# First-chunk product order for the projection stages: ordering between PE writes and the DVE reads of the transposed activations in PSUM

A Trainium2 kernel in raw Bass, reviewed for correctness before it was run.

## The reference

~~~python
import math
import jax, jax.numpy as jnp
from jax import lax
import numpy as np
D_MODEL = 1024
BATCH = 1
SEQ = 256
DEPTH = 2
N_MIXERS = 2
D_FF = 2816
HG_HEADS = 8
HG_KEY = D_MODEL // HG_HEADS
HG_VAL = D_MODEL // HG_HEADS
HG_CHUNK = 64
FOX_HEADS = 16
FOX_HEAD_DIM = D_MODEL // FOX_HEADS
Q_BLOCK = 128
N_HG_LAYERS = (DEPTH + 1) // 2
N_FOX_LAYERS = DEPTH // 2
EPS = 1e-6
MASK_VALUE = -1e30
MIN_GATE = 1e-30
def rmsnorm(x, g):
    x32 = x.astype(jnp.float32)
    y = x32 * lax.rsqrt(jnp.mean(x32 * x32, axis=-1, keepdims=True) + EPS)
    return (y * g.astype(jnp.float32)).astype(x.dtype)
def swiglu(h, w_in, w_out):
    gate, up = jnp.split(h @ w_in, 2, axis=-1)
    return (jax.nn.silu(gate) * up) @ w_out
def hgrn2_mixer(h, w_in, lb, out_norm_g, w_out):
    B, T, _ = h.shape
    C = HG_CHUNK
    n = T // C
    q, z_f, i, g = jnp.split(h @ w_in, 4, axis=-1)
    z32 = z_f.astype(jnp.float32)
    lb = lb.astype(jnp.float32)
    f = lb + (1.0 - lb) * jax.nn.sigmoid(z32)
    log_f = jnp.log(jnp.maximum(f, MIN_GATE))
    k = (1.0 - lb) * jax.nn.sigmoid(-z32)
    q = jax.nn.silu(q.astype(jnp.float32))
    v = i.astype(jnp.float32)
    def to_chunks(a, d):
        return a.reshape(B, n, C, HG_HEADS, d).transpose(1, 0, 3, 2, 4)
    qc, kc, lfc = to_chunks(q, HG_KEY), to_chunks(k, HG_KEY), to_chunks(log_f, HG_KEY)
    vc = to_chunks(v, HG_VAL)
    causal = jnp.tril(jnp.ones((C, C), dtype=bool))[:, :, None]
    def step(S, inp):
        qb, kb, vb, lb_c = inp
        b = jnp.cumsum(lb_c, axis=2)
        o_inter = jnp.einsum('bhtk,bhkv->bhtv', qb * jnp.exp(b), S)
        diff = b[:, :, :, None, :] - b[:, :, None, :, :]
        decay = jnp.where(causal, jnp.exp(jnp.where(causal, diff, 0.0)), 0.0)
        scores = jnp.einsum('bhtk,bhtsk,bhsk->bhts', qb, decay, kb)
        o_intra = jnp.einsum('bhts,bhsv->bhtv', scores, vb)
        b_last = b[:, :, -1:, :]
        k_dec = kb * jnp.exp(b_last - b)
        S_new = jnp.exp(b_last[:, :, 0, :])[..., None] * S + jnp.einsum('bhsk,bhsv->bhkv', k_dec, vb)
        return S_new, o_inter + o_intra
    S0 = jnp.zeros((B, HG_HEADS, HG_KEY, HG_VAL), jnp.float32)
    _, o = lax.scan(step, S0, (qc, kc, vc, lfc))
    o = o.transpose(1, 0, 3, 2, 4).reshape(B, T, HG_HEADS, HG_VAL)
    o = rmsnorm(o, out_norm_g).reshape(B, T, D_MODEL)
    o = o * jax.nn.silu(g.astype(jnp.float32))
    return o.astype(h.dtype) @ w_out
def fox_mixer(h, w_in, b_f, q_norm_g, k_norm_g, w_out):
    B, T, _ = h.shape
    H, Dh = FOX_HEADS, FOX_HEAD_DIM
    nb = T // Q_BLOCK
    D = D_MODEL
    proj = h @ w_in
    q, k, v, g, z_f = jnp.split(proj, [D, 2 * D, 3 * D, 4 * D], axis=-1)
    q = rmsnorm(q.reshape(B, T, H, Dh), q_norm_g).transpose(0, 2, 1, 3)
    k = rmsnorm(k.reshape(B, T, H, Dh), k_norm_g).transpose(0, 2, 1, 3)
    v = v.reshape(B, T, H, Dh).transpose(0, 2, 1, 3)
    log_f = jax.nn.log_sigmoid(z_f.astype(jnp.float32) + b_f.astype(jnp.float32))
    c = jnp.cumsum(log_f, axis=1).transpose(0, 2, 1)
    qb = q.reshape(B, H, nb, Q_BLOCK, Dh).transpose(2, 0, 1, 3, 4)
    cq = c.reshape(B, H, nb, Q_BLOCK).transpose(2, 0, 1, 3)
    scale = 1.0 / math.sqrt(Dh)
    key_pos = jnp.arange(T)
    def block(args):
        qi, cqi, start = args
        s = jnp.einsum('bhqd,bhkd->bhqk', qi, k).astype(jnp.float32) * scale
        s = s + cqi[..., None] - c[:, :, None, :]
        qpos = start + jnp.arange(Q_BLOCK)
        s = jnp.where(key_pos[None, :] <= qpos[:, None], s, MASK_VALUE)
        p = jax.nn.softmax(s, axis=-1)
        return jnp.einsum('bhqk,bhkd->bhqd', p.astype(v.dtype), v)
    o = lax.map(block, (qb, cq, jnp.arange(nb) * Q_BLOCK))
    o = o.transpose(1, 0, 3, 2, 4).reshape(B, T, D)
    o = o * jax.nn.sigmoid(g)
    return o @ w_out
def first_inputs(seed: int = 0) -> dict:
    key = jax.random.key(seed)
    ks = jax.random.split(key, 16)
    f32 = jnp.float32
    D = D_MODEL
    def w(k, shape, fan_in):
        return jax.random.normal(k, shape, f32) * (fan_in ** -0.5)
    return {
        "x": jax.random.normal(ks[0], (BATCH, SEQ, D), f32),
        "norm_g": 1.0 + 0.05 * jax.random.normal(ks[1], (DEPTH, 3, D), f32),
        "ffn_w_in": w(ks[2], (DEPTH, 2, D, 2 * D_FF), D),
        "ffn_w_out": w(ks[3], (DEPTH, 2, D_FF, D), D_FF),
        "hg_w_in": w(ks[4], (N_HG_LAYERS, D, 4 * D), D),
        "hg_lb_logits": 0.5 * jax.random.normal(ks[5], (N_HG_LAYERS, HG_HEADS * HG_KEY), f32),
        "hg_out_norm_g": 1.0 + 0.05 * jax.random.normal(ks[6], (N_HG_LAYERS, HG_VAL), f32),
        "hg_w_out": w(ks[7], (N_HG_LAYERS, D, D), D),
        "fox_w_in": w(ks[8], (N_FOX_LAYERS, D, 4 * D + FOX_HEADS), D),
        "fox_b_f": 2.0 + 0.5 * jax.random.normal(ks[9], (N_FOX_LAYERS, FOX_HEADS), f32),
        "fox_q_norm_g": 1.0 + 0.05 * jax.random.normal(ks[10], (N_FOX_LAYERS, FOX_HEAD_DIM), f32),
        "fox_k_norm_g": 1.0 + 0.05 * jax.random.normal(ks[11], (N_FOX_LAYERS, FOX_HEAD_DIM), f32),
        "fox_w_out": w(ks[12], (N_FOX_LAYERS, D, D), D),
    }
def first_block(x, norm_g, ffn_w_in, ffn_w_out, hg_w_in, hg_lb_logits, hg_out_norm_g, hg_w_out,
              fox_w_in, fox_b_f, fox_q_norm_g, fox_k_norm_g, fox_w_out):
    p = jax.nn.softmax(hg_lb_logits.astype(jnp.float32), axis=0)
    lbs = jnp.cumsum(p, axis=0) - p[0]
    for layer in range(DEPTH):
        j = layer // N_MIXERS
        x = x + 0.5 * swiglu(rmsnorm(x, norm_g[layer, 0]), ffn_w_in[layer, 0], ffn_w_out[layer, 0])
        hn = rmsnorm(x, norm_g[layer, 1])
        if layer % N_MIXERS == 0:
            x = x + hgrn2_mixer(hn, hg_w_in[j], lbs[j], hg_out_norm_g[j], hg_w_out[j])
        else:
            x = x + fox_mixer(hn, fox_w_in[j], fox_b_f[j], fox_q_norm_g[j], fox_k_norm_g[j], fox_w_out[j])
        x = x + 0.5 * swiglu(rmsnorm(x, norm_g[layer, 2]), ffn_w_in[layer, 1], ffn_w_out[layer, 1])
    return x
DEPTH_2 = 1
CHUNK = 64
SB_HEADS = 8
SB_HEAD_DIM = 64
SB_WIDTH = SB_HEADS * SB_HEAD_DIM
DA_HEADS = 4
DA_HEAD_DIM = 64
DA_V_DIM = 2 * DA_HEAD_DIM
DA_QK_WIDTH = DA_HEADS * 2 * DA_HEAD_DIM
DA_V_WIDTH = DA_HEADS * DA_V_DIM
N_SUB = 3
NEG = -1e30
IN_SIZES = (SB_WIDTH, SB_WIDTH, SB_WIDTH, DA_QK_WIDTH, DA_QK_WIDTH, DA_V_WIDTH, D_MODEL, D_MODEL)
IN_WIDTH = sum(IN_SIZES)
IN_SPLITS = tuple(int(v) for v in np.cumsum(IN_SIZES)[:-1])
def rms_norm(x, g):
    x32 = x.astype(jnp.float32)
    y = x32 * lax.rsqrt(jnp.mean(x32 * x32, axis=-1, keepdims=True) + EPS)
    return (y * g.astype(jnp.float32)).astype(x.dtype)
def swiglu_2(u, w_gate, w_up, w_down):
    return (jax.nn.silu(u @ w_gate) * (u @ w_up)) @ w_down
def to_blocks(t):
    b, h, s, d = t.shape
    return t.reshape(b, h, s // Q_BLOCK, Q_BLOCK, d).transpose(2, 0, 1, 3, 4)
def from_blocks(t):
    nb, b, h, qb, d = t.shape
    return t.transpose(1, 2, 0, 3, 4).reshape(b, h, nb * qb, d)
def stick_breaking_attention(q, k, v):
    s_len = q.shape[2]
    scale = 1.0 / math.sqrt(q.shape[-1])
    spos = jnp.arange(s_len)
    tpos = spos.reshape(s_len // Q_BLOCK, Q_BLOCK)
    def block(args):
        qi, ti = args
        z = jnp.einsum('bhqd,bhkd->bhqk', qi, k).astype(jnp.float32) * scale
        before = spos[None, :] < ti[:, None]
        log_fail = jnp.where(before, jax.nn.log_sigmoid(-z), 0.0)
        later = lax.cumsum(log_fail, axis=3, reverse=True) - log_fail
        w = jnp.where(before, jnp.exp(jax.nn.log_sigmoid(z) + later), 0.0)
        return jnp.einsum('bhqk,bhkd->bhqd', w.astype(v.dtype), v)
    return from_blocks(lax.map(block, (to_blocks(q), tpos)))
def differential_attention(q1, q2, k1, k2, v, lam):
    s_len = q1.shape[2]
    n_heads = q1.shape[1]
    scale = 1.0 / math.sqrt(q1.shape[-1])
    slopes = jnp.asarray(2.0 ** (-8.0 * (np.arange(n_heads) + 1) / n_heads), dtype=jnp.float32)
    spos = jnp.arange(s_len)
    tpos = spos.reshape(s_len // Q_BLOCK, Q_BLOCK)
    def block(args):
        qi1, qi2, ti = args
        allowed = (spos[None, :] // CHUNK) <= (ti[:, None] // CHUNK)
        dist = jnp.abs(ti[:, None] - spos[None, :]).astype(jnp.float32)
        bias = -slopes[:, None, None] * dist
        s1 = jnp.einsum('bhqd,bhkd->bhqk', qi1, k1).astype(jnp.float32) * scale + bias
        s2 = jnp.einsum('bhqd,bhkd->bhqk', qi2, k2).astype(jnp.float32) * scale + bias
        p = (jax.nn.softmax(jnp.where(allowed, s1, NEG), axis=-1)
             - lam * jax.nn.softmax(jnp.where(allowed, s2, NEG), axis=-1))
        return jnp.einsum('bhqk,bhkd->bhqd', p.astype(v.dtype), v)
    return from_blocks(lax.map(block, (to_blocks(q1), to_blocks(q2), tpos)))
def token_mixer(u, w_in, lq1, lk1, lq2, lk2, subln, w_branch_sb, w_branch_da, w_out, lambda_init):
    b, s, _ = u.shape
    proj = u @ w_in
    qa, ka, va, qd, kd, vd, ga, gd = jnp.split(proj, IN_SPLITS, axis=-1)
    def heads(t, h):
        return t.reshape(b, s, h, -1).transpose(0, 2, 1, 3)
    ya = stick_breaking_attention(heads(qa, SB_HEADS), heads(ka, SB_HEADS), heads(va, SB_HEADS))
    ya = ya.transpose(0, 2, 1, 3).reshape(b, s, SB_WIDTH)
    qd = qd.reshape(b, s, DA_HEADS, 2, DA_HEAD_DIM).transpose(0, 2, 3, 1, 4)
    kd = kd.reshape(b, s, DA_HEADS, 2, DA_HEAD_DIM).transpose(0, 2, 3, 1, 4)
    f32 = jnp.float32
    lam = (jnp.exp(jnp.sum(lq1.astype(f32) * lk1.astype(f32)))
           - jnp.exp(jnp.sum(lq2.astype(f32) * lk2.astype(f32))) + lambda_init)
    yd = differential_attention(qd[:, :, 0], qd[:, :, 1], kd[:, :, 0], kd[:, :, 1],
                                heads(vd, DA_HEADS), lam)
    yd = rms_norm(yd, subln) * (1.0 - lambda_init)
    yd = yd.transpose(0, 2, 1, 3).reshape(b, s, DA_V_WIDTH)
    merged = jax.nn.sigmoid(ga) * (ya @ w_branch_sb) + jax.nn.sigmoid(gd) * (yd @ w_branch_da)
    return merged @ w_out
def second_inputs(seed: int = 0) -> dict:
    key = jax.random.key(seed)
    ks = jax.random.split(key, 24)
    f32 = jnp.float32
    def dense(k, shape, fan_in):
        return jax.random.normal(k, shape, f32) * fan_in ** -0.5
    L, D, F = DEPTH_2, D_MODEL, D_FF
    return {
        "x": jax.random.normal(ks[0], (BATCH, SEQ, D), f32),
        "c": jax.random.normal(ks[1], (BATCH, D), f32),
        "w_ada": dense(ks[2], (L, D, N_SUB * 3 * D), D),
        "b_ada": 0.01 * jax.random.normal(ks[3], (L, N_SUB * 3 * D), f32),
        "norm_pre": 1.0 + 0.05 * jax.random.normal(ks[4], (L, N_SUB, D), f32),
        "norm_post": 1.0 + 0.05 * jax.random.normal(ks[5], (L, N_SUB, D), f32),
        "ffn1_w_gate": dense(ks[6], (L, D, F), D),
        "ffn1_w_up": dense(ks[7], (L, D, F), D),
        "ffn1_w_down": dense(ks[8], (L, F, D), F),
        "w_in": dense(ks[9], (L, D, IN_WIDTH), D),
        "da_lambda_q1": 0.1 * jax.random.normal(ks[10], (L, DA_HEAD_DIM), f32),
        "da_lambda_k1": 0.1 * jax.random.normal(ks[11], (L, DA_HEAD_DIM), f32),
        "da_lambda_q2": 0.1 * jax.random.normal(ks[12], (L, DA_HEAD_DIM), f32),
        "da_lambda_k2": 0.1 * jax.random.normal(ks[13], (L, DA_HEAD_DIM), f32),
        "da_subln": 1.0 + 0.05 * jax.random.normal(ks[14], (L, DA_V_DIM), f32),
        "w_branch_sb": dense(ks[15], (L, SB_WIDTH, D), SB_WIDTH),
        "w_branch_da": dense(ks[16], (L, DA_V_WIDTH, D), DA_V_WIDTH),
        "w_out": dense(ks[17], (L, D, D), D),
        "ffn2_w_gate": dense(ks[18], (L, D, F), D),
        "ffn2_w_up": dense(ks[19], (L, D, F), D),
        "ffn2_w_down": dense(ks[20], (L, F, D), F),
    }
def second_block(x, c, w_ada, b_ada, norm_pre, norm_post, ffn1_w_gate, ffn1_w_up, ffn1_w_down,
              w_in, da_lambda_q1, da_lambda_k1, da_lambda_q2, da_lambda_k2, da_subln,
              w_branch_sb, w_branch_da, w_out, ffn2_w_gate, ffn2_w_up, ffn2_w_down):
    b = x.shape[0]
    h = x
    for l in range(DEPTH_2):
        lambda_init = 0.8 - 0.6 * math.exp(-0.3 * l)
        mod = (jax.nn.silu(c) @ w_ada[l] + b_ada[l]).reshape(b, N_SUB, 3, D_MODEL)
        def sublayer(h, i, fn, resid_w):
            shift = mod[:, i, 0, None, :]
            scale = mod[:, i, 1, None, :]
            gate = mod[:, i, 2, None, :]
            u = rms_norm(h, norm_pre[l, i]) * (1.0 + scale) + shift
            return h + resid_w * gate * rms_norm(fn(u), norm_post[l, i])
        h = sublayer(h, 0, lambda u: swiglu_2(u, ffn1_w_gate[l], ffn1_w_up[l], ffn1_w_down[l]), 0.5)
        h = sublayer(h, 1, lambda u: token_mixer(u, w_in[l], da_lambda_q1[l], da_lambda_k1[l],
                                                 da_lambda_q2[l], da_lambda_k2[l], da_subln[l],
                                                 w_branch_sb[l], w_branch_da[l], w_out[l],
                                                 lambda_init), 1.0)
        h = sublayer(h, 2, lambda u: swiglu_2(u, ffn2_w_gate[l], ffn2_w_up[l], ffn2_w_down[l]), 0.5)
    return h
def setup_inputs(seed=0):
    out = dict(first_inputs(seed))
    for name, value in second_inputs(seed + 1).items():
        if name != "x":
            out[name + "_2"] = value
    return out
def reference(
    x, norm_g, ffn_w_in, ffn_w_out, hg_w_in, hg_lb_logits, hg_out_norm_g, hg_w_out, fox_w_in,
    fox_b_f, fox_q_norm_g, fox_k_norm_g, fox_w_out, c_2, w_ada_2, b_ada_2, norm_pre_2,
    norm_post_2, ffn1_w_gate_2, ffn1_w_up_2, ffn1_w_down_2, w_in_2, da_lambda_q1_2,
    da_lambda_k1_2, da_lambda_q2_2, da_lambda_k2_2, da_subln_2, w_branch_sb_2, w_branch_da_2,
    w_out_2, ffn2_w_gate_2, ffn2_w_up_2, ffn2_w_down_2,
):
    x = first_block(
        x, norm_g, ffn_w_in, ffn_w_out, hg_w_in, hg_lb_logits, hg_out_norm_g, hg_w_out,
        fox_w_in, fox_b_f, fox_q_norm_g, fox_k_norm_g, fox_w_out,
    )
    return second_block(
        x, c_2, w_ada_2, b_ada_2, norm_pre_2, norm_post_2, ffn1_w_gate_2, ffn1_w_up_2,
        ffn1_w_down_2, w_in_2, da_lambda_q1_2, da_lambda_k1_2, da_lambda_q2_2, da_lambda_k2_2,
        da_subln_2, w_branch_sb_2, w_branch_da_2, w_out_2, ffn2_w_gate_2, ffn2_w_up_2,
        ffn2_w_down_2,
    )
_drawn_inputs = setup_inputs
def setup_inputs(seed=0):
    import zlib
    import numpy as np
    out = dict(_drawn_inputs(seed))
    spreads = {}
    factors = {'fox_q_norm_g': 7.245,
     'fox_k_norm_g': 8.0,
     'b_ada_2': 4.715,
     'da_lambda_q1_2': 40.574,
     'da_lambda_k1_2': 64.0,
     'da_lambda_q2_2': 2.96,
     'da_subln_2': 12.908}
    for name, (base, spread) in spreads.items():
        noise = np.random.default_rng([zlib.crc32(name.encode()), seed]).standard_normal(out[name].shape)
        drawn = base * np.exp(spread * noise) if base else spread * noise
        out[name] = __import__('jax').numpy.asarray(drawn.astype(out[name].dtype))
    for name, factor in factors.items():
        out[name] = (out[name] * factor).astype(out[name].dtype)
    return out
~~~

## The kernel before

This version failed with a data race:

~~~text
PsumBankConflict: PSUM bank conflict (core 0): PE WRITE(ps) and the earlier DVE READ(ps) both use PSUM bank 0, partitions 0-31, and nothing orders them: the earlier instruction is DVE instruction #116 and engine PE is only synchronized with DVE instructions through #109. Two engines may not access one 2048-byte PSUM bank within the same 32-partition quadrant at the same time, reads included and whether or not their bytes overlap (here partitions 0-127 on DVE and 0-127 on PE): the bank is one single-ported RAM per partition and the hardware does not arbitrate. On trn2 the NEFF runs to completion and NRT reports TRAINIUM_NC_ERROR_TYPE_PSUM_COLLISION (NRT_EXEC_COMPLETED_WITH_ERR, code 1004), a colliding read can return corrupted data and a colliding Activation or DVE write is mostly dropped; measured for every pairing of a PE write, an Activation read or write and a DVE read or write in one block, clean across quadrants and across banks. Order the two with a semaphore wait, or put them on different banks. (neuron-cc's scheduler fences such pairs, in a pass concourse does not run; Tile serializes the accesses to each PSUM bank.)
[cut]
~~~

Parts that the change does not touch are left out, as marked.

~~~python
import math
from contextlib import ExitStack
import numpy as np
import concourse.bass as bass
import concourse.mybir as mybir
from concourse.alu_op_type import AluOpType as ALU
F32 = mybir.dt.float32
F32R = mybir.dt.float32r
U8 = mybir.dt.uint8
ACT = mybir.ActivationFunctionType
AX_X = mybir.AxisListType.X
P = 128
T = 256
TILES = T // P
D = 1024
KD = D // P
F = 2816
FC = 256
NF = F // FC
COLS = 512
HALF = D // COLS
SLOT = 4 * COLS
SLOTS = 4
EPS = 1e-6
HG_H = 8
FOX_H, FOX_D = 16, 64
SB_H, SB_D = 8, 64
DA_H, DA_D, DA_V = 4, 64, 128
CHUNK = 64
LAMBDA_INIT = 0.8 - 0.6 * math.exp(-0.3 * 0)
NEG = -1e30
MIN_GATE = 1e-30
LN_LOW = 2.0 ** -40
LN_SCALE = 2.0 ** 64
RESID = (0.5, 1.0, 0.5)
ADA_W = 3 * D
ADA_U = 128
ADA_N = ADA_W // ADA_U
FOX_IN = 4 * D + FOX_H
TM_IN = 5120
UP_BANK, HT_BANK, SMALL_BANK = 4, 6, 7
CONSTS = ("ident", "ones", "cum", "neg_suffix", "neg_ones", "before", "before_add", "no_mask", "causal_add")
LEVELS = (0, 1, 2, 4, 8, 16, 32, 64)
LEVEL_AT = (0,) + tuple(P + (P // 2) * n for n in range(len(LEVELS)))
HG_ORDER = (1, 0, 2, 3)
# ... lines 46 to 69 left out
class Stage:
    def __init__(self, kind, chunks, filled, seen, name, turned=None, norm=None):
        self.kind, self.chunks, self.filled = kind, chunks, tuple(filled)
        self.ffn, self.kept = seen["ffn"], seen["kept"]
        self.result = seen["result"]
        self.name, self.turned, self.norm = name, turned, norm
def plan():
    filled, stages = [0] * SLOTS, []
    seen = {"ffn": 0, "kept": 0, "result": 0}
    def add(kind, chunks, **more):
        stages.append(Stage(kind, chunks, filled, seen, **more))
        if kind == "ffn":
            for s, n in enumerate((chunks - 1, chunks, chunks - 1, 2)):
                filled[s] += n
            seen["ffn"] += 1
        else:
            for s in range(SLOTS):
                filled[s] += 1 if kind == "branch" else chunks // 2
            if kind == "in":
                seen["kept"] += chunks - 2
        if kind in ("ffn", "out"):
            seen["result"] += 1
    add("ffn", NF, name="ffn", turned=0, norm=0)
    add("in", 8, name="hg_in", turned=1, norm=1)
    add("out", 2, name="hg_out", turned=2)
    add("ffn", NF, name="ffn", turned=3, norm=2)
    add("ffn", NF, name="ffn", turned=4, norm=3)
    add("in", 8, name="fox_in", turned=5, norm=4)
    add("out", 2, name="fox_out", turned=6)
    add("ffn", NF, name="ffn", turned=7, norm=5)
    add("ffn", NF, name="ffn", turned=8, norm=6)
    add("in", 10, name="tm_in", turned=9, norm=7)
    add("branch", 4, name="branch")
    add("out", 2, name="tm_out", turned=10)
    add("ffn", NF, name="ffn", turned=11, norm=8)
    return stages
class InOrder:
# ... lines 107 to 118 left out
def build(nc, a, out):
# ... lines 120 to 122 left out
    with ctx:
        def sb(name, shape, dtype=F32):
            return ctx.enter_context(nc.sbuf_tensor(name, shape, dtype))
        def sem(name):
            return ctx.enter_context(nc.semaphore(name))
# ... lines 128 to 152 left out
        ps = ctx.enter_context(nc.psum_tensor("ps", [P, 8, COLS], F32))
        C = {n: consts[:, i * P:(i + 1) * P] for i, n in enumerate(CONSTS)}
        causal_wide = consts[:, 7 * P:9 * P]
        ident = C["ident"]
        ROWS_A = 116
# ... lines 158 to 242 left out
        src_ready = sem("src_ready")
        turned = sem("turned")
        actT_hi_ready, actT_ready = sem("actT_hi_ready"), sem("actT_ready")
        up0_done = sem("up0_done")
        gate_ready, hidden_ready = sem("gate_ready"), sem("hidden_ready")
# ... lines 248 to 272 left out
            "tm_turned", "tm_q_ready", "tm_k_ready", "bias_loaded"))
        sb_z, sb_sp, sb_soft, sb_sum, sb_arg, sb_w, sb_y, ya_hi, ya_ready = (sem(n) for n in (
            "sb_z", "sb_sp", "sb_soft", "sb_sum", "sb_arg", "sb_w", "sb_y", "ya_hi", "ya_ready"))
        da_scored, da_max, da_exp, da_p, da_pT, da_pT_ready, da_y = (sem(n) for n in (
            "da_scored", "da_max", "da_exp", "da_p", "da_pT", "da_pT_ready", "da_y"))
        yd_sq, yd_mean, yd_std, yd_normed, yd_turned, yd_hi, yd_ready, tm_gates = (sem(n) for n in (
            "yd_sq", "yd_mean", "yd_std", "yd_normed", "yd_turned", "yd_hi", "yd_ready", "tm_gates"))
        tm_gd_kept = sem("tm_gd_kept")
        stored = sem("stored")
        def tiled(w):
            return w.rearrange("(k p) n -> p k n", p=P)
        ffn_w = []
        for layer, i in ((0, 0), (0, 1), (1, 0), (1, 1)):
            w_in = tiled(a["ffn_w_in"][layer, i])
            ffn_w.append((w_in[:, :, 0:F], w_in[:, :, F:2 * F], a["ffn_w_out"][layer, i]))
        for i in (1, 2):
            ffn_w.append((tiled(a[f"ffn{i}_w_gate_2"][0]), tiled(a[f"ffn{i}_w_up_2"][0]), a[f"ffn{i}_w_down_2"][0]))
        proj_w = {"hg_in": tiled(a["hg_w_in"][0]), "hg_out": tiled(a["hg_w_out"][0]),
                  "fox_in": tiled(a["fox_w_in"][0]), "fox_out": tiled(a["fox_w_out"][0]),
                  "tm_in": tiled(a["w_in_2"][0]), "tm_out": tiled(a["w_out_2"][0])}
        branch_w = [tiled(a["w_branch_sb_2"][0]), tiled(a["w_branch_da_2"][0])]
        w_ada = tiled(a["w_ada_2"][0])
        def acc(half, t):
            return ps[:, HALF * t + half, :]
        def turned_bank(b):
            return ps[:, b, :].rearrange("p (k t) -> p k t", k=4), slice(4 * (b % 2), 4 * (b % 2) + 4), \
                slice((b // 2) * P, (b // 2 + 1) * P)
        def result_done(engine, st, t):
            if t == 0:
                engine.wait_ge(result0_done, st.result + 1)
            else:
                engine.wait_ge(split_used[3], st.filled[3] + (2 if st.kind == "ffn" else 1))
        def first_slot(st, c):
            if isinstance(c, int) and c < 2:
                return ((0, st.filled[0]), (3, st.filled[3]))[c]
            return 0, st.filled[0] + c - 1
        following = {id(st): nxt for st, nxt in zip(stages, stages[1:] + [None])}
        def fox_head(g, hh):
            return 8 * (g // 2) + 2 * hh + g % 2
        block = ctx.enter_context(nc.Block())
        @block.sync
        def _(sp):
            def free(s, n):
                if positive(n):
                    sp.wait_ge(lo_ready[s], n)
            def up_weights(st, c):
                w_gate, w_up, _ = ffn_w[st.ffn]
                for half, (s, n) in enumerate((first_slot(st, c), (1, st.filled[1] + c))):
                    free(s, n)
                    to = raw[:, s, :].rearrange("p (k n) -> p k n", k=4)
                    ks = slice(4 * half, 4 * half + 4)
                    nc.sync.dma_start(to[:, :, 0:FC], w_gate[:, ks, bass.ds(c * FC, FC)]).then_inc(raw_loaded[s], 16)
                    nc.sync.dma_start(to[:, :, FC:COLS], w_up[:, ks, bass.ds(c * FC, FC)]).then_inc(raw_loaded[s], 16)
            def down_weights(st, c, s, fills):
                free(s, st.filled[s] + fills)
                rows = ffn_w[st.ffn][2].rearrange("(c k p) n -> p c k n", p=P, k=2)[:, bass.ds(c, 1), :, :]
                to = raw[:, s:s + 1, :].rearrange("p c (k n) -> p c k n", k=2)
                for k in range(2):
                    nc.sync.dma_start(to[:, :, k, :], rows[:, :, k, :]).then_inc(raw_loaded[s], 16)
            def proj_pair(st, i):
                for s in range(SLOTS):
                    c, k = 2 * (HG_ORDER[i] if st.name == "hg_in" else i) + s // 2, 4 * (s % 2)
                    free(s, st.filled[s] + i)
                    to = raw[:, s, :].rearrange("p (k n) -> p k n", k=4)
                    for part in range(2):
                        ks = slice(k + 2 * part, k + 2 * part + 2)
                        nc.sync.dma_start(to[:, 2 * part:2 * part + 2, :],
                                          proj_w[st.name][:, ks, bass.ds(c * COLS, COLS)]).then_inc(raw_loaded[s], 16)
            def load_x(t):
                nc.sync.dma_start(x[:, t, :], a["x"][0, t * P:(t + 1) * P, :]).then_inc(x_loaded[t], 16)
            load_x(0)
            for st in stages:
                if st.kind == "ffn":
                    up_weights(st, 0)
                    if st.norm == 0:
                        load_x(1)
                    up_weights(st, 1)
                    down_weights(st, 0, 2, 0)
                    up_weights(st, 2)
                    with sp.Fori(1, NF - 2) as c:
                        down_weights(st, c, 2, c)
                        up_weights(st, c + 2)
                    down_weights(st, NF - 2, 2, NF - 2)
                    down_weights(st, NF - 1, 3, 1)
                elif st.kind == "branch":
                    for s in range(SLOTS):
                        free(s, st.filled[s])
                        to = raw[:, s, :].rearrange("p (k n) -> p k n", k=4)
                        n = slice(COLS * (s // 2), COLS * (s // 2) + COLS)
                        for part in range(2):
                            ks = slice(2 * part, 2 * part + 2)
                            nc.sync.dma_start(to[:, ks, :], branch_w[s % 2][:, ks, n]).then_inc(raw_loaded[s], 16)
                else:
                    proj_pair(st, 0)
                    if st.name == "hg_in":
                        for i in range(1, st.chunks // 2):
                            proj_pair(st, i)
                    elif st.chunks > 2:
                        with sp.Fori(1, st.chunks // 2) as i:
                            proj_pair(st, i)
            for t in range(TILES):
                sp.wait_ge(x_ready, 2 * 8 + t + 1)
                nc.sync.dma_start(out[0, t * P:(t + 1) * P, :], x[:, t, :]).then_inc(stored, 16)
            sp.wait_ge(stored, 32)
        @block.gpsimd
        def _(pool):
            step = InOrder(pool, pool_step)
            nc.gpsimd.memset(eps_col, EPS).then_inc(eps_ready, 1)
            def split_lo(s, n):
                pool.wait_ge(hi_ready[s], n + 1)
                nc.gpsimd.tensor_tensor(w_lo[:, s, :], raw[:, s, :], w_hi[:, s, :].bitcast(F32), ALU.subtract)\
                    .then_inc(lo_ready[s], 1)
            def split_gate_weights(st):
                for s in (2, 3):
                    split_lo(s, st.filled[s] + st.chunks // 2 - 1)
            pool.wait_ge(levels_loaded, 16)
            pool.wait_ge(hT_turned, NF + 1)
            nc.gpsimd.tensor_copy(levels, levels_raw).then_inc(levels_ready, 1)
            pool.wait_ge(levels_ready, 1)
            nc.gpsimd.memset(hg_sc_flat, 0.0).then_inc(hg_zeroed, 1)
            pool.wait_ge(turned, 4 * (by_name["hg_out"].turned + 1))
            pool.wait_ge(c_ready, 1)
            def ada_load(piece, u, s):
                nc.gpsimd.dma_start(ada_raw[:, s, :, :], w_ada[:, :, bass.ds(piece * ADA_W + u * ADA_U, ADA_U)])\
                    .then_inc(ada_loaded[s], 16)
            def ada_unit(piece, i, s):
                u = 2 * i + s
                n = piece * ADA_N + u
                r = ada_raw[:, s, :, :]
                pool.wait_ge(ada_loaded[s], 16 * (piece * (ADA_N // 2) + i + 1))
                nc.gpsimd.tensor_tensor(r, r, c_silu[:, :].unsqueeze(2).to_broadcast([P, KD, ADA_U]), ALU.mult)\
                    .then_inc(ada_scaled, 1)
                pool.wait_ge(ada_scaled, n + 1)
                nc.gpsimd.tensor_tensor(r[:, 0:4, :], r[:, 0:4, :], r[:, 4:8, :], ALU.add).then_inc(ada_by4, 1)
                pool.wait_ge(ada_by4, n + 1)
                nc.gpsimd.tensor_tensor(r[:, 0:2, :], r[:, 0:2, :], r[:, 2:4, :], ALU.add).then_inc(ada_by2, 1)
                pool.wait_ge(ada_by2, n + 1)
                nc.gpsimd.tensor_tensor(ada_acc[:, bass.ds(u * ADA_U, ADA_U)], r[:, 0, :], r[:, 1, :], ALU.add)\
                    .then_inc(ada_summed, 1)
                pool.wait_ge(ada_summed, n + 1)
            for piece in range(3):
                if piece:
                    pool.wait_ge(ada_reduced, piece)
                for s in range(2):
                    ada_load(piece, s, s)
                if piece == 2:
                    split_gate_weights(by_name["fox_in"])
                with pool.Fori(0, ADA_N // 2 - 1) as i:
                    for s in range(2):
                        ada_unit(piece, i, s)
                        ada_load(piece, 2 * i + 2 + s, s)
                for s in range(2):
                    ada_unit(piece, ADA_N // 2 - 1, s)
            pool.wait_ge(ada_reduced, 3)
            nc.gpsimd.dma_start(tm_bias.rearrange("p h n -> p (h n)"), a["da_bias"]).then_inc(bias_loaded, 16)
            split_gate_weights(by_name["tm_in"])
            for s in (0, 2, 1, 3):
                split_lo(s, by_name["branch"].filled[s])
            for s in (0, 1):
                split_lo(s, by_name["tm_out"].filled[s])
        @block.tensor
        def _(pe):
            def three(to, hi, lo, whi, wlo, start, stop):
                nc.tensor.matmul(to, hi, whi, start=start, stop=False, skip_group_check=True)
                nc.tensor.matmul(to, hi, wlo, start=False, stop=False, skip_group_check=True)
                return nc.tensor.matmul(to, lo, whi, start=False, stop=stop, skip_group_check=True)
            def turn_tile(st, src, t):
                pe.wait_ge(src_ready, 2 * st.turned + t + 1)
                for k in range(KD):
                    last = nc.tensor.transpose(ps[:, 2 * t + k // 4, (k % 4) * P:(k % 4 + 1) * P],
                                               src[:, t, k * P:(k + 1) * P], ident)
                    if k % 4 == 3:
                        last.then_inc(turned, 1)
            def turn_next(st, t):
                nxt = following[id(st)]
                if nxt is not None and nxt.norm is not None:
                    turn_tile(nxt, xn, t)
            def tile_product(st, to, b, t, between=None):
                tok = slice(t * P, (t + 1) * P)
                for k in range(KD):
                    s, w = 2 * b + k // 4, slice((k % 4) * COLS, (k % 4 + 1) * COLS)
                    if k == KD - 2 and between is not None:
                        between()
                    if k % 4 == 0:
                        pe.wait_ge(actT_ready, 4 * st.turned + 2 * t + k // 4 + 1)
                        pe.wait_ge(lo_ready[s], st.filled[s] + 1)
                    last = three(to, actT_hi[:, k, tok], actT_lo[:, k, tok], w_hi[:, s, w], w_lo[:, s, w],
                                 k == 0, k == KD - 1)
                    if k % 4 == 3 and t == TILES - 1:
                        last.then_inc(split_used[s], 1)
                return last
            def rounded_first(st, to, b, t, between=None):
                tok = slice(t * P, (t + 1) * P)
                for half in range(2):
                    s = 2 * b + half
                    pe.wait_ge(actT_hi_ready, 4 * st.turned + 2 * t + half + 1)
                    pe.wait_ge(lo_ready[s], st.filled[s] + 1)
                    for kk in range(4):
                        k, w = 4 * half + kk, slice(kk * COLS, (kk + 1) * COLS)
                        for part in (w_hi, w_lo):
                            nc.tensor.matmul(to, actT_hi[:, k, tok], part[:, s, w], start=k == 0 and part is w_hi, stop=False,
                                             skip_group_check=True)
                    if half and between is not None:
                        between()
                    pe.wait_ge(actT_ready, 4 * st.turned + 2 * t + half + 1)
                    for kk in range(4):
                        k, w = 4 * half + kk, slice(kk * COLS, (kk + 1) * COLS)
                        last = nc.tensor.matmul(to, actT_lo[:, k, tok], w_hi[:, s, w], start=False, stop=k == KD - 1,
                                                skip_group_check=True)
                    if t == TILES - 1:
                        last.then_inc(split_used[s], 1)
                return last
            def first_chunk(st, banks, tile0_done):
                rounded_first(st, banks[0], 0, 0, lambda: turn_tile(st, xn, 1)).then_inc(tile0_done, 1)
                rounded_first(st, banks[1], 0, 1)
            def after_first_chunk(st):
                if st.norm == 0:
                    turn_vectors()
                if st.norm >= 6:
                    gate_wide_row(st.norm - 6)
            def after_second_chunk(st):
                if st.norm >= 6:
                    pe.wait_ge(gate_row_ready, st.norm - 6 + 1)
                if st.norm in (3, 4, 6):
                    ada_reduce({3: 0, 4: 1, 6: 2}[st.norm])
            def ffn(st):
                filled, n = st.filled, st.ffn * NF
                def up(c, s):
                    slot, fills = (1, filled[1] + c) if s else first_slot(st, c)
                    pe.wait_ge(lo_ready[slot], fills + 1)
                    for t in range(TILES):
                        if s == 0:
                            pe.wait_ge(hidden_ready, 2 * (n + c) - 1 + t)
                        for kk in range(4):
                            k = 4 * s + kk
                            w = slice(kk * COLS, (kk + 1) * COLS)
                            tok = slice(t * P, (t + 1) * P)
                            last = three(ps[:, UP_BANK + t, :], actT_hi[:, k, tok], actT_lo[:, k, tok],
                                         w_hi[:, slot, w], w_lo[:, slot, w], k == 0, k == KD - 1)
                        if s == 1 and t == 0:
                            last.then_inc(up0_done, 1)
                    last.then_inc(split_used[slot], 1)
                def turn_hidden(c):
                    pe.wait_ge(hidden_ready, 2 * (n + c + 1))
                    for f in range(2):
                        for t in range(TILES):
                            last = nc.tensor.transpose(ps[:, HT_BANK, f * T + t * P:f * T + (t + 1) * P],
                                                       hidden[:, t, f * P:(f + 1) * P], ident)
                    last.then_inc(hT_turned, 1)
                def turn_hidden_tile(c, t):
                    pe.wait_ge(hidden_ready, 2 * (n + c) + t + 1)
                    for f in range(2):
                        last = nc.tensor.transpose(ps[:, HT_BANK + t, f * P:(f + 1) * P], hidden[:, t, f * P:(f + 1) * P],
                                                   ident)
                    last.then_inc(hT_turned, 1)
                def down(c, start):
                    pe.wait_ge(hT_ready, st.ffn * (NF - 1) + c + 1)
                    pe.wait_ge(lo_ready[2], filled[2] + c + 1)
                    for f in range(2):
                        for t in range(TILES):
                            last = down_half(2, f, t, start and f == 0)
                    last.then_inc(split_used[2], 1)
                def down_half(s, f, t, start=False, stop=False, hi=hT_hi, lo=hT_lo, at=0):
                    tok = slice((t - at) * P, (t - at + 1) * P)
                    for half in range(HALF):
                        w = slice(f * D + half * COLS, f * D + (half + 1) * COLS)
                        last = three(acc(half, t), hi[:, f, tok], lo[:, f, tok], w_hi[:, s, w], w_lo[:, s, w], start, stop)
                    return last
                if n:
                    pe.wait_ge(hidden_ready, 2 * n)
                first_chunk(st, [ps[:, UP_BANK + t, :] for t in range(TILES)], up0_done)
                after_first_chunk(st)
                up(1, 0)
                after_second_chunk(st)
                if st.norm == 0:
                    pe.wait_ge(cols_ready, 1)
                turn_hidden(0)
                up(1, 1)
                down(0, True)
                with pe.Fori(2, NF - 1) as c:
                    up(c, 0)
                    turn_hidden(c - 1)
                    up(c, 1)
                    down(c - 1, False)
                up(NF - 1, 0)
                turn_hidden(NF - 2)
                up(NF - 1, 1)
                pe.wait_ge(hT_ready, (st.ffn + 1) * (NF - 1))
                turn_hidden_tile(NF - 1, 0)
                pe.wait_ge(lo_ready[2], filled[2] + NF - 1)
                pe.wait_ge(lo_ready[3], filled[3] + 2)
                for t in range(TILES):
                    for f in range(2):
                        last = down_half(2, f, t)
                    if t == 0:
                        turn_hidden_tile(NF - 1, 1)
                    else:
                        last.then_inc(split_used[2], 1)
                    pe.wait_ge(hT_last_ready, 2 * st.ffn + t + 1)
                    for f in range(2):
                        last = down_half(3, f, t, stop=f == 1, hi=hT_last_hi, lo=hT_last_lo, at=t)
                    last.then_inc(split_used[3] if t else result0_done, 1)
                turn_next(st, 0)
            def chunk(st, i, b):
                filled = st.filled
                if not (isinstance(i, int) and i == 0):
                    pe.wait_ge(kept0, st.kept + 2 * i + b - 1)
                    pe.wait_ge(kept1, st.kept + 2 * i + b - 1)
                for s in (2 * b, 2 * b + 1):
                    pe.wait_ge(lo_ready[s], filled[s] + i + 1)
                    for t in range(TILES):
                        tok = slice(t * P, (t + 1) * P)
                        for kk in range(4):
                            k = 4 * (s % 2) + kk
                            w = slice(kk * COLS, (kk + 1) * COLS)
                            last = three(acc(b, t), actT_hi[:, k, tok], actT_lo[:, k, tok],
                                         w_hi[:, s, w], w_lo[:, s, w], k == 0, k == KD - 1)
                        if s % 2 and t == 0:
                            last.then_inc(proj0_done, 1)
                    last.then_inc(split_used[s], 1)
            def proj(st):
                first_chunk(st, [acc(0, t) for t in range(TILES)], proj0_done)
                after_first_chunk(st)
                chunk(st, 0, 1)
                after_second_chunk(st)
                with pe.Fori(1, st.chunks // 2 - 1) as i:
                    chunk(st, i, 0)
                    chunk(st, i, 1)
            def gate_part(st, b, half, t, to):
                s, n = 2 * b + half, st.chunks // 2
                tok = slice(t * P, (t + 1) * P)
                pe.wait_ge(lo_ready[s], st.filled[s] + n)
                for kk in range(4):
                    k, w = 4 * half + kk, slice(kk * COLS, (kk + 1) * COLS)
                    last = three(to, actT_hi[:, k, tok], actT_lo[:, k, tok], w_hi[:, s, w], w_lo[:, s, w],
                                 k == 0, k == KD - 1)
                if t == TILES - 1:
                    last.then_inc(split_used[s], 1)
                elif half:
                    last.then_inc(gates0_done, 1)
            def gate_chunk(st, b):
                for half in range(2):
                    for t in range(TILES):
                        gate_part(st, b, half, t, acc(b, t))
            def out_proj(st, src):
                if st.name != "hg_out":
                    turn_tile(st, src, 0)
                rounded_first(st, acc(0, 0), 0, 0, lambda: turn_tile(st, src, 1))
                tile_product(st, acc(1, 0), 1, 0).then_inc(result0_done, 1)
                rounded_first(st, acc(0, 1), 0, 1)
                turn_next(st, 0)
                tile_product(st, acc(1, 1), 1, 1)
            def wait_kept(st):
                pe.wait_ge(kept0, st.kept + st.chunks - 2)
                pe.wait_ge(kept1, st.kept + st.chunks - 2)
            def ada_reduce(piece):
                pe.wait_ge(ada_summed, ADA_N * (piece + 1))
                if piece:
                    pe.wait_ge(mod_ready, piece)
                for u in range(ADA_N):
                    last = nc.tensor.matmul(ps[:, SMALL_BANK, u:u + 1], ada_acc[:, u * P:(u + 1) * P],
                                            C["ones"][:, 0:1], start=True, stop=True)
                last.then_inc(ada_reduced, 1)
            def gate_wide_row(i):
                pe.wait_ge(diag_ready, i + 1)
                for k in range(KD):
                    last = nc.tensor.matmul(ps[:, HT_BANK + k // 4, (k % 4) * P:(k % 4 + 1) * P], C["ones"],
                                            gate_diag[:, k, :], start=True, stop=True)
                last.then_inc(gate_wide, 1)
            def hgrn(st):
                def turn(src, kind):
                    for t in range(TILES):
                        for h in range(HG_H):
                            last = nc.tensor.transpose(ps[:, 4 + 2 * t + h // 4, (h % 4) * P:(h % 4 + 1) * P],
                                                       src[:, t, h * P:(h + 1) * P], ident)
                            if h % 4 == 3:
                                last.then_inc(hg_turned, 1)
                def unit(c, t, between=None):
                    i, b = c // 2, c % 2
                    tok = slice(t * P, (t + 1) * P)
                    pe.wait_ge((kept0, kept1)[t], st.kept + c - 1)
                    for s in (2 * b, 2 * b + 1):
                        pe.wait_ge(lo_ready[s], st.filled[s] + i + 1)
                        if s % 2 and between is not None:
                            between()
                        for kk in range(4):
                            k, w = 4 * (s % 2) + kk, slice(kk * COLS, (kk + 1) * COLS)
                            last = three(acc(b, t), actT_hi[:, k, tok], actT_lo[:, k, tok],
                                         w_hi[:, s, w], w_lo[:, s, w], k == 0, k == KD - 1)
                        if t:
                            last.then_inc(split_used[s], 1)
# ... lines 664 to 737 left out
            def fox(st):
# ... lines 739 to 758 left out
                pe.wait_ge(fx_negc_ready, 2)
                for kind in (1, 0):
                    if kind == 0:
                        pe.wait_ge(fx_gate, 3)
                    for k in range(KD):
                        for t in range(TILES):
                            pe.wait_ge(fx_normed, t + 1)
                            last = nc.tensor.transpose(
                                ps[:, 4 * kind + k // 2, (k % 2) * T + t * P:(k % 2) * T + (t + 1) * P],
                                fx_p[:, t, kind * D + k * P:kind * D + (k + 1) * P], ident)
                        if k % 2:
                            last.then_inc(fx_turned, 1)
# ... lines 771 to 825 left out
            def token_mixer(st):
# ... lines 827 to 874 left out
                def gates(n):
                    for _ in range(n):
                        b, half, t = parts.pop(0)
                        if b and not half and not t:
                            pe.wait_ge(tm_gd_kept, 2)
                        gate_part(st, b, half, t, ps[:, 6 + t, :])
# ... lines 881 to 959 left out
            for st in stages:
                if st.norm == 0:
                    turn_tile(st, xn, 0)
                if st.kind == "ffn":
                    ffn(st)
                elif st.name == "hg_in":
# ... lines 966 to 969 left out
                elif st.name == "tm_in":
                    proj(st)
                    token_mixer(st)
                elif st.kind == "branch":
                    branch(st)
                else:
                    out_proj(st, {"hg_out": hg_o, "fox_out": fx_p[:, :, 2 * D:3 * D], "tm_out": tm_p[:, :, 3072:4096]}[st.name])
        @block.scalar
        def _(act):
# ... lines 979 to 984 left out
            def turn(st, b):
                act.wait_ge(turned, 4 * st.turned + b + 1)
                src, ks, tok = turned_bank(b)
                if st.name == "hg_out":
# ... lines 989 to 1025 left out
            def second_chunk(st):
                if st.kind == "ffn":
                    split_hi(3, st.filled[3])
            def after_ffn(st, nxt):
# ... lines 1030 to 1096 left out
            def proj(st, keep):
                filled = st.filled
                def pair(i):
                    for b in range(2):
# ... lines 1101 to 1103 left out
                        nc.scalar.copy(keep[:, 0, bass.ds((2 * i + b) * COLS, COLS)], acc(b, 0)).then_inc(kept0, 1)
                        if isinstance(i, int) and b == 0:
                            wide(st)
                pair(0)
# ... lines 1108 to 1326 left out
            for st in stages:
                nxt = following[id(st)]
                if st.kind == "ffn":
                    ffn(st)
                    after_ffn(st, nxt)
# ... lines 1332 to 1336 left out
                elif st.name == "tm_in":
                    proj(st, tm_p)
                    token_mixer(st)
                elif st.kind == "branch":
                    split_hi(0, nxt.filled[0])
                    split_hi(1, nxt.filled[1])
# ... lines 1343 to 1350 left out
        def _(dve):
# ... lines 1352 to 1356 left out
            def turn(st, b):
                dve.wait_ge(actT_hi_ready, 4 * st.turned + b + 1)
                src, ks, tok = turned_bank(b)
                lo, hi = actT_lo[:, ks, tok], actT_hi[:, ks, tok].bitcast(F32)
# ... lines 1361 to 1370 left out
                else:
                    i = st.norm - 6
                    if b >= 2:
                        dve.wait_ge(actT_ready, 4 * st.turned + b - 1)
                    whole = modulated[:, b % 2, :].rearrange("p (k t) -> p k t", k=4)
                    for kk in range(4):
# ... lines 1377 to 1380 left out
                    last = nc.vector.tensor_tensor(lo, whole, hi, ALU.subtract)
                last.then_inc(actT_ready, 1)
            def norm(st, t):
                dve.wait_ge(stds, 2 * st.norm + t + 1)
                step(nc.vector.reciprocal(n_rstd[:, t:t + 1], n_std[:, t:t + 1]))
                nc.vector.tensor_scalar(xn[:, t, :], x[:, t, :], n_rstd[:, t:t + 1], None, ALU.mult).then_inc(src_ready, 1)
            def diagonal_gate(st):
                if st.norm >= 6:
                    i = st.norm - 6
                    dve.wait_ge(mod_ready, i + 1)
                    dve.wait_ge(actT_ready, 4 * st.turned + 4)
                    nc.vector.tensor_tensor(gate_diag, ident.unsqueeze(1).to_broadcast([P, KD, P]),
                                            mod_gate[:, i, :].unsqueeze(2).to_broadcast([P, KD, P]), ALU.mult)\
# ... lines 1394 to 1406 left out
            def residual(st, t):
                if st.result < 6:
                    result_done(dve, st, t)
                    for half in range(HALF):
                        at = x[:, t, half * COLS:(half + 1) * COLS]
                        last = nc.vector.scalar_tensor_tensor(at, acc(half, t), 1.0 if st.kind == "out" else 0.5, at,
                                                              ALU.mult, ALU.add)
                        if half == 0:
# ... lines 1415 to 1426 left out
            def second_chunk(st):
                if st.kind == "ffn":
                    split_lo(3, st.filled[3])
            def after_ffn(st, nxt):
# ... lines 1431 to 1834 left out
            for st in stages:
                nxt = following[id(st)]
                if st.kind == "ffn":
                    ffn(st)
                    after_ffn(st, nxt)
# ... lines 1840 to 1844 left out
                elif st.name == "tm_in":
                    proj(st, tm_p)
                    token_mixer(st)
                elif st.kind == "branch":
                    branch(st)
                else:
                    after_out(st, nxt)
INPUTS = ("x", "norm_g", "ffn_w_in", "ffn_w_out", "hg_w_in", "hg_lb_logits", "hg_out_norm_g", "hg_w_out", "fox_w_in",
# ... lines 1853 to 1856 left out
def kernel(**inputs):
# ... lines 1858 to 1862 left out
    dram = {name: nc.dram_tensor(f"{name}_dram", v.shape, mybir.dt.from_np(v.dtype), kind="ExternalInput").ap()
            for name, v in arrays.items()}
    out = nc.dram_tensor("out_dram", (1, T, D), F32, kind="ExternalOutput").ap()
# ... lines 1866 to 1869 left out
~~~

## The change

The first product of each FFN or projection stage runs the matmuls that need only the rounded activations (`actT_hi`) before those that need the remainder (`actT_lo`), so PE can start early. In the projection stages this product accumulates into the PSUM bank that has just held the transposed activations. The change makes PE wait there until DVE has taken the remainder out of that bank. FFN stages accumulate into banks 4 and 5 and keep the early start.

~~~diff
--- before.py
+++ after.py
@@ -464,8 +464,10 @@
             def rounded_first(st, to, b, t, between=None):
                 tok = slice(t * P, (t + 1) * P)
                 for half in range(2):
                     s = 2 * b + half
+                    if half == 0 and st.kind != "ffn":
+                        pe.wait_ge(actT_ready, 4 * st.turned + 2 * t + 1)
                     pe.wait_ge(actT_hi_ready, 4 * st.turned + 2 * t + half + 1)
                     pe.wait_ge(lo_ready[s], st.filled[s] + 1)
                     for kk in range(4):
                         k, w = 4 * half + kk, slice(kk * COLS, (kk + 1) * COLS)
~~~

## The check

The check is the build for the chip, then a run in the instruction-level simulator with its race detector on. The run must end, and the outputs must be finite and agree with the reference within bounds. The ways it can end:

A. it passes
B. a data race: two accesses to the same memory (SBUF, PSUM or DRAM) that nothing orders, a PSUM bank conflict among them
C. a semaphore race: a wait that different increments can meet, or an increment or clear that is not ordered with a wait and can change what the wait sees
D. deadlock or hang: instructions wait on each other for ever, whether the build finds the cycle, the simulator stops, or the run times out
E. NaN or inf turns up in an output or on the way
F. wrong values: finite, but they differ from the reference by more than the check allows
G. a read of memory that was never written or still holds another tile's data, or an access out of bounds
H. the build refuses the kernel: no space, an operand or instruction that the hardware rules do not allow, or a check of the builder such as low-precision accumulation
I. the chip stops the program with an error

## The review, before the run

**The reported conflict.** `turn_tile` transposes tile t into banks 2t and 2t+1. ACT reads bank b for `actT_hi`. DVE then reads the same bank for `actT_lo`, after `dve.wait_ge(actT_hi_ready, 4 * st.turned + b + 1)`. In `proj` and `out_proj`, `rounded_first` accumulates into `acc(0, t)`, which is `ps[:, 2 * t, :]`. With only `actT_hi_ready` awaited, its first matmul overwrote bank 0 while DVE could still be reading it. That matches the message: bank 0, PE write, earlier DVE read.

A residual read of bank 0 cannot be the culprit. `turn_next` waits on `src_ready`, which DVE raises after the residual in its own order.

**The new count.** DVE increments `actT_ready` once per b. Waiting for `4 * st.turned + 2 * t + 1` therefore means b = 2t is finished. For t=0 that is b=0 and bank 0; for t=1 it is b=2 and bank 2. These are exactly the banks of `acc(0, 0)` and `acc(0, 1)`. Where a turn takes several DVE instructions, `last.then_inc(actT_ready, 1)` sits on the last of them.

**The other banks.**
- `chunk(st, 0, 1)` writes banks 1 and 3. By then both `rounded_first` calls have waited up to +4. Safe.
- `tile_product(st, acc(1, 0), 1, 0)` itself waits only for +1 at k=0 before writing bank 1. The half-1 wait in the preceding `rounded_first` already reached +2. Safe.
- `tile_product(st, acc(1, 1), 1, 1)` writes bank 3 after +4. Safe.
- `between` runs before the +2 wait, but it writes banks 2 and 3. Their previous readers come before the second `src_ready` of the stage, which `turn_tile` awaits. Visible for residual and norm, inferred for mixer outputs.
- `turn_next(st, 0)` writes banks 0 and 1 after tile 0's residual and norm. Safe.
- The FFN exemption is sound: its first chunk uses `UP_BANK + t`, banks 4 and 5, and `hidden_ready` covers the previous FFN's readers. `down` reaches banks 0 to 3 only after all four `actT_ready` waits.

**Deadlock.** The same value was already awaited at the end of half 0. The wait moves ahead of eight matmuls that carry no increment, and ahead of two other waits. `between` runs only in half 1, so PE withholds no signal it used to give before this point. For t=1 the wait needs b=2, whose transposes were issued by `between` during t=0. No new cycle.

**Semaphores.** `actT_ready` is raised only in the DVE `turn` shown. It is never cleared in the code shown and rises by 4 per turned stage. In `out_proj`, the next stage's turn can push it past the current stage's +4, but that only over-satisfies a `wait_ge`. `split_used` still gets one increment per slot at t=1, and `up0_done`/`proj0_done` one after tile 0.

**SBUF reuse.** `turn_next` lets tile 0's `actT` columns be replaced while the last product reads only tile 1's columns. Safe.

**Accumulation and numerics.** `start` is true only for k=0 with `w_hi`, and `stop` falls on the last low product. The interleaved transposes go to other banks, so their zero regions do not clear this sum. The three products per k are all present; only the order of addition differs.

**Least trust.** The earlier run stopped at this conflict, so later stages may not have been exercised with `rounded_first`. The hidden bodies of `hgrn`, `fox`, `token_mixer` and `branch` could hold another unordered pair, most likely around `src_ready` for the output projections. Nothing visible points to one.

Chances: A 0.80, B 0.11, C 0.01, D 0.03, E 0.01, F 0.02, G 0.01, H 0.01, I 0.00.

Forecast: A

## The result

The version passed the check. It also gave the right result on a Trainium2 chip.

## Why

The two runs differ only in the added wait. Without it the race detector stopped at a PE write and an earlier DVE read of `ps` bank 0. With it the whole kernel passes, so that wait is what orders the reported pair.

**What collided.** `turn_tile` puts tile t's transposes into banks 2t and 2t+1. ACT rounds bank b into `actT_hi`. DVE then takes the remainder behind `dve.wait_ge(actT_hi_ready, 4 * st.turned + b + 1)`. In the projection stages `rounded_first` accumulates into `acc(0, t)`, which is `ps[:, HALF * t + half, :]` with HALF = 2, so bank 2t.

In the old code PE's first matmul for tile 0 waited for `actT_hi_ready` at `4 * st.turned + 1`. That is the same value that releases DVE's remainder step for b = 0. One signal let both engines into one bank.

**What orders them now.** `pe.wait_ge(actT_ready, 4 * st.turned + 2 * t + 1)` comes before the first matmul. DVE raises `actT_ready` once per b, on the last instruction of that step. For t = 0 the count is +1, meaning b = 0 and bank 0 are finished. For t = 1 it is +3, meaning b = 2 and bank 2 are finished.

A slip in this expression would be easy. Dropping `2 * t` would leave bank 2 open, because the tile 0 product has waited only to +2. Dropping the final 1 would let the count left by the previous turned stage satisfy the wait at t = 0. Limiting the guard to `"in"` stages would leave `out_proj` without it, though it too passes `acc(0, 0)` and `acc(0, 1)`. These variants were not run.

**The other banks.** Bank 1 is first overwritten in `tile_product(st, acc(1, 0), 1, 0)` for an output projection. By then the half-1 wait of the preceding `rounded_first` has reached +2. Bank 3, and both banks of `chunk(st, 0, 1)`, come after the tile 1 product has waited to +4.

**The FFN exemption.** FFN stages pass `ps[:, UP_BANK + t, :]`, banks 4 and 5, while the transposes occupy banks 0 to 3. `down` writes banks 0 to 3 only after `first_chunk` has waited to +4. The passing run includes every FFN stage without the early wait.

**No new cycle.** PE already waited for this same value after the eight rounded matmuls of half 0. Those matmuls carry no `then_inc`, so PE holds back no signal by waiting sooner. The work behind b = 0 needs the tile 0 transposes, which PE issued earlier. The work behind b = 2 needs the tile 1 transposes, which `between()` issued during the tile 0 product.

**The sum.** The wait changes neither the matmuls nor their order. The tile 1 transposes issued in mid-sum go to banks 2 and 3. The Trainium skill's PSUM page says a starting matmul clears the written bits of its own bank only, so the open sum in bank 0 keeps its bits.

**Not settled.** The error text does not name the stage in which the conflict arose. No run shows whether the wait is needed at t = 1 or in the output projections taken alone. Parts of the DVE and ACT turn code are left out, so the exact reads of the banks are not visible, in the modulated stages (`st.norm` of 6 and above) or in the others.

## On a chip

This version also gave the right result on a Trainium2 chip, so little is left open for it. In general, the Trainium skill's PSUM page says the hardware does not arbitrate a collision and that corrupted reads were measured near the edge of the overlap window even without the error. A right result on a chip is therefore weaker evidence of ordering than the semaphore count in the code.

## The review in hindsight

The forecast was right. The deciding step was matching counts to banks: "Waiting for `4 * st.turned + 2 * t + 1` therefore means b = 2t is finished", together with the observation that b = 2t is exactly the bank `acc(0, t)` writes. The deadlock argument was also sound: the same value was already awaited a few matmuls later, and no increment lies in between.

One step was thinner than it reads. For the FFN exemption the review says "`hidden_ready` covers the previous FFN's readers" of banks 4 and 5. An FFN that follows a projection can have mixer work as a later user of those banks. The printed `fox` code transposes into banks 4 to 7, for example, and `hidden_ready` says nothing about its readers. That ordering has to come from other waits, such as those on `src_ready`, `actT_hi_ready` and `actT_ready`, which the review did not trace for these banks. The change does not touch it, and the run found no conflict there.

The worry that later stages might hide another unordered pair was fair given an earlier run that stopped at a conflict. The passing run answers it for this version.

## What to carry to other kernels

When a product is started early on a partial operand, check where it accumulates as well as what it reads. If the destination bank still holds the source of the missing operand, the semaphore that makes the early inputs ready may also release another engine's read of that bank. Count the wait against the last reader of each bank, tile by tile, and guard by bank rather than by address. When moving a wait earlier, confirm that the waiting engine raises nothing between the old place and the new one.
